# A change to a kernel

A Trainium2 kernel in raw Bass. Each change is traced through the code before it is run; then its result is given, and at the end why.

## The inputs

From the reference program:

~~~python
D_MODEL = 1024
BATCH = 1
SEQ = 2048
DEPTH = 2
N_META = 16
BLOCK = 128
ROPE_THETA = 10000.0
NORM_EPS = 1e-6
NEG_INF = -1e30
A_HEADS = 16
A_KV_HEADS = 2
A_HEAD_DIM = D_MODEL // A_HEADS
A_GROUP = A_HEADS // A_KV_HEADS
A_WINDOW = 128
A_Q_W = A_HEADS * A_HEAD_DIM
A_KV_W = A_KV_HEADS * A_HEAD_DIM
A_QKV = A_Q_W + 2 * A_KV_W
B_HEADS = 16
B_NOPE = 64
B_ROPE = 32
B_V = 64
B_Q_RANK = D_MODEL // 4
B_KV_RANK = D_MODEL // 8
B_IN = B_Q_RANK + B_KV_RANK + B_ROPE
N_GROUPS = 4
EXPERTS_PER_GROUP = 8
N_EXPERTS = N_GROUPS * EXPERTS_PER_GROUP
TOP_K = 2
D_EXPERT = D_MODEL // 4
MOE_BLOCK = 128
N_A_LAYERS = (DEPTH + 1) // 2
N_B_LAYERS = DEPTH // 2
kernel_name = "hybrid_swa_sink_mla_hier_moe_meta"
_drawn_inputs = setup_inputs
def setup_inputs(seed: int = 0) -> dict:
    key = jax.random.key(seed)
    ks = iter(jax.random.split(key, 32))
    f32 = jnp.float32
    def nrm(shape):
        return jax.random.normal(next(ks), shape, f32)
    def dense(shape, fan_in):
        return nrm(shape) * (fan_in ** -0.5)
    def gain(shape):
        return 1.0 + 0.02 * nrm(shape)
    return {
        "x": nrm((BATCH, SEQ, D_MODEL)),
        "meta_tokens": nrm((N_META, D_MODEL)),
        "attn_norm": gain((DEPTH, D_MODEL)),
        "ffn_norm": gain((DEPTH, D_MODEL)),
        "final_norm": gain((D_MODEL,)),
        "a_w_qkv": dense((N_A_LAYERS, D_MODEL, A_QKV), D_MODEL),
        "a_b_qkv": 0.02 * nrm((N_A_LAYERS, A_QKV)),
        "a_sinks": 0.5 * nrm((N_A_LAYERS, A_HEADS)),
        "a_w_o": dense((N_A_LAYERS, A_Q_W, D_MODEL), A_Q_W),
        "a_b_o": 0.02 * nrm((N_A_LAYERS, D_MODEL)),
        "b_w_in": dense((N_B_LAYERS, D_MODEL, B_IN), D_MODEL),
        "b_q_norm": gain((N_B_LAYERS, B_Q_RANK)),
        "b_kv_norm": gain((N_B_LAYERS, B_KV_RANK)),
        "b_w_uq": dense((N_B_LAYERS, B_Q_RANK, B_HEADS * (B_NOPE + B_ROPE)), B_Q_RANK),
        "b_w_ukv": dense((N_B_LAYERS, B_KV_RANK, B_HEADS * (B_NOPE + B_V)), B_KV_RANK),
        "b_w_o": dense((N_B_LAYERS, B_HEADS * B_V, D_MODEL), B_HEADS * B_V),
        "moe_w_group": dense((DEPTH, D_MODEL, N_GROUPS), D_MODEL),
        "moe_b_group": 0.01 * nrm((DEPTH, N_GROUPS)),
        "moe_w_router": dense((DEPTH, D_MODEL, N_EXPERTS), D_MODEL),
        "moe_b_router": 0.01 * nrm((DEPTH, N_EXPERTS)),
        "moe_w_gate": dense((DEPTH, N_EXPERTS, D_MODEL, D_EXPERT), D_MODEL),
        "moe_w_up": dense((DEPTH, N_EXPERTS, D_MODEL, D_EXPERT), D_MODEL),
        "moe_w_down": dense((DEPTH, N_EXPERTS, D_EXPERT, D_MODEL), D_EXPERT),
    }
def setup_inputs(seed=0):
    import zlib
    import numpy as np
    out = dict(_drawn_inputs(seed))
    spreads = {}
    factors = {'final_norm': 2.877,
     'a_sinks': 6.854,
     'b_q_norm': 5.696,
     'b_kv_norm': 6.176,
     'moe_b_group': 3.599}
    for name, (base, spread) in spreads.items():
        noise = np.random.default_rng([zlib.crc32(name.encode()), seed]).standard_normal(out[name].shape)
        drawn = base * np.exp(spread * noise) if base else spread * noise
        out[name] = __import__('jax').numpy.asarray(drawn.astype(out[name].dtype))
    for name, factor in factors.items():
        out[name] = (out[name] * factor).astype(out[name].dtype)
    return out
~~~

## The kernel

This version passes the check below. Parts that the changes do not touch are left out, as marked.

~~~python
import math
from contextlib import ExitStack
import concourse.bass as bass
import numpy as np
from concourse import mybir
F32 = mybir.dt.float32
F32R = mybir.dt.float32r
BF16 = mybir.dt.bfloat16
I32 = mybir.dt.int32
U32 = mybir.dt.uint32
ALU = mybir.AluOpType
ACT = mybir.ActivationFunctionType
AX = mybir.AxisListType
P = 128
D = 1024
DC = D // P
SEQ = 2048
META = 16
NT = 1 + SEQ // P
ROWS = NT * P
EPS = 1e-6
MASKED = -1e30
HEADS, HD = 16, 64
QW, KVW = HEADS * HD, 2 * HD
QKV = QW + 2 * KVW
BAND = META + 2 * P
A_SCALE = HD ** -0.5
QR, KVR, ROPE = D // 4, D // 8, 32
B_IN = QR + KVR + ROPE
QD = HD + ROPE
B_SCALE = QD ** -0.5
KEYS = META + SEQ
# ... lines 33 to 37 left out
STRIDE = CAP + OVER * P
# ... lines 39 to 69 left out
def over_steps(eng, first, last, loop_from, loop_to, body, unroll=2):
# ... lines 71 to 78 left out
class Space:
# ... lines 80 to 85 left out
    def sb(self, name, shape, dt=F32):
        return self.ctx.enter_context(self.nc.sbuf_tensor(f"{self.tag}_{name}", shape, dt))
    def ps(self, name, shape, dt=F32):
        return self.ctx.enter_context(self.nc.psum_tensor(f"{self.tag}_{name}", shape, dt))
    def sem(self, name):
        self.taken.append(self.nc.alloc_semaphore(f"{self.tag}_{name}"))
# ... lines 92 to 102 left out
def attention_a(nc, io, dram):
    with ExitStack() as ctx:
# ... lines 105 to 108 left out
        GW = [512, 512, QKV - 1024]
# ... lines 110 to 128 left out
        k_hi, k_lo = s.sb("k_hi", [P, 4, BAND], F32R), s.sb("k_lo", [P, 4, BAND], F32R)
# ... lines 130 to 134 left out
        pT = s.sb("pT", [P, 3, 4 * P])
# ... lines 136 to 146 left out
        PRJ = s.ps("PRJ", [P, 512])
        S = s.ps("S", [P, 2, 2, 512])
        PT = s.ps("PT", [P, 2, 512])
        O = s.ps("O", [P, 512])
# ... lines 151 to 162 left out
        added = s.sem("added")
# ... lines 164 to 169 left out
        masked = s.sem("masked")
        exped = s.sem("exped")
# ... lines 172 to 188 left out
        with nc.Block() as block:
            @block.sync
            def _(sp):
# ... lines 192 to 222 left out
                for k in range(4):
                    for g in range(2):
                        at = META * (2 * k + g)
                        sp.dma_start(vmeta[at:at + META, k, HD * g:HD * g + HD], v[0:META, 0, HD * g:HD * g + HD]).then_inc(vm_ready, 16)
# ... lines 227 to 233 left out
                for b in range(2):
                    sp.wait_ge(o_out[b], 16 * ((NT + 1 - b) // 2))
            @block.gpsimd
            def _(pool):
# ... lines 238 to 244 left out
                def norm(n):
                    pool.wait_ge(squared, n + 1)
                    if n >= 2:
                        pool.wait_ge(added, 3 * (n - 2) + 3)
# ... lines 249 to 264 left out
                def scale(H):
# ... lines 266 to 272 left out
                    nc.gpsimd.tensor_tensor(pmeta[:, H % 2, :].rearrange("p (h k) -> p h k", k=META), heads[:, :, 0:META],
                                            by.unsqueeze(2).to_broadcast([P, 8, META]), ALU.mult).then_inc(scaled, 1)
                    pool.drain()
                for n in range(NT):
# ... lines 277 to 282 left out
                    pool.wait_ge(added, 3 * n + 2)
# ... lines 284 to 287 left out
                    nc.gpsimd.tensor_tensor(qr[:, 0:QW].rearrange("p (h g d) -> p g h d", g=2, d=HD),
                                            qk[:, n % 2, 0:QW].rearrange("p (g h d) -> p g h d", g=2, d=HD),
                                            rot[:, 0:QW].rearrange("p (g h d) -> p g h d", g=2, d=HD), ALU.add).then_inc(roped, 1)
                    if n >= 1 and live(n + 1):
                        norm(n + 1)
                    pool.wait_ge(added, 3 * n + 3)
# ... lines 294 to 299 left out
            def _(act):
# ... lines 301 to 318 left out
                def raise_k(n):
# ... lines 320 to 327 left out
                    nc.scalar.copy(k_hi[:, n % 4, META + P:BAND], PRJ[:, 0:P]).then_inc(qk_high, 1)
# ... lines 329 to 339 left out
                for c in range(DC):
                    act.wait_ge(w_in[c % NS], 16 * (c // NS + 1))
                    nc.scalar.activation(w_hi[:, c, :], staged[c % NS], ACT.Copy, scale=gcol[:, c:c + 1]).then_inc(w_high, 1)
# ... lines 343 to 347 left out
                for q in range(NP + 6):
                    n, k = divmod(q, PAIRS)
                    job(n, k)
                    if q < NP:
                        H, i = divmod(q, 4)
                        act.wait_ge(masked, q + 1)
# ... lines 354 to 359 left out
                        for g in range(2):
                            last = nc.scalar.activation(prob[:, H % 3, i, g, :], z[:, q % 2, g, :], ACT.Exp, bias=negmax[:, H % 2, 2 * i + g:2 * i + g + 1],
                                                        scale=-1.0, accum_out=psum_row[:, H % 2, 2 * i + g:2 * i + g + 1])
                        last.then_inc(exped, 1)
                        if i == 3:
                            act.wait_ge(sink_in, H + 1)
                            nc.scalar.activation(sexp[:, H % 2, :], sarg[:, H % 2, :], ACT.Exp).then_inc(sink_exped, 1)
                    u = q - 6
                    if 0 <= u < NP:
                        H, i = divmod(u, 4)
                        if i % 2:
# ... lines 371 to 373 left out
                            nc.scalar.copy(pT[:, u % 3, :], PT[:, 1, :]).then_inc(copied_act, 1)
# ... lines 375 to 377 left out
            def _(dve):
# ... lines 379 to 382 left out
                def add(n, g):
# ... lines 384 to 387 left out
                    to, r = slice(512 * g, 512 * g + min(GW[g], QW + KVW - 512 * g)), rstd[:, n % 2:n % 2 + 1]
# ... lines 389 to 393 left out
                    last.then_inc(added, 1)
# ... lines 395 to 398 left out
                def lower_k(n):
# ... lines 400 to 405 left out
                    nc.vector.tensor_tensor(k_lo[:, n % 4, META + P:BAND], PRJ[:, 0:P], last, ALU.subtract).then_inc(qk_low, 1)
# ... lines 407 to 417 left out
                def denominators(H):
                    dve.wait_ge(sink_exped, H + 1)
                    dve.wait_ge(exped, 4 * H + 4)
                    if H >= 2:
                        dve.wait_ge(scaled, 3 * (H - 2) + 3)
                    nc.vector.tensor_tensor(den[:, H % 2, :], psum_row[:, H % 2, :], sexp[:, H % 2, :], ALU.add).then_inc(totalled, 1)
                    dve.drain()
                    nc.vector.reciprocal(rden[:, H % 2, :, :].rearrange("p i g -> p (i g)"), den[:, H % 2, :]).then_inc(den_ready, 1)
                def keep_o(H):
# ... lines 427 to 430 left out
                    nc.vector.tensor_copy(oT[:, n % 2, 512 * b:512 * b + 512], O[:, :]).then_inc(o_ready, 1)
# ... lines 432 to 447 left out
                for q in range(NP + 8):
# ... lines 449 to 451 left out
                    if q < NP:
                        H, i = divmod(q, 4)
                        dve.wait_ge(scored, q + 1)
                        if q >= 2:
                            dve.wait_ge(exped, q - 1)
                        for g in range(2):
                            j = 2 * i + g
                            last = nc.vector.tensor_tensor_reduce(out=z[:, q % 2, g, :], in0=S[:, q % 2, g, 0:BAND], in1=mask[:, min(n, 2), :],
                                                                  scale=-A_SCALE, scalar=negsinks[:, 2 * k + g:2 * k + g + 1], op0=ALU.add, op1=ALU.min,
                                                                  accum_out=negmax[:, H % 2, j:j + 1])
                        last.then_inc(masked, 1)
                        if i == 3:
                            dve.drain()
                            nc.vector.tensor_tensor(sarg[:, H % 2, :], psinks[:, 8 * (H % 2):8 * (H % 2) + 8], negmax[:, H % 2, :], ALU.add).then_inc(sink_in, 1)
# ... lines 466 to 469 left out
                    if 0 <= u < NP:
                        H, i = divmod(u, 4)
                        if i % 2 == 0:
# ... lines 473 to 475 left out
                            nc.vector.tensor_copy(pT[:, u % 3, :], PT[:, 0, :]).then_inc(copied_dve, 1)
# ... lines 477 to 482 left out
            def _(pe):
                pe.wait_ge(early, 32)
                def flip_x(n, b):
                    if n >= 1 and b == 0:
                        pe.wait_ge(added, 3 * n)
# ... lines 488 to 496 left out
                def project(n, g):
# ... lines 498 to 501 left out
                    else:
                        pe.wait_ge(added, 3 * n + g)
                    to, w = PRJ[:, 0:GW[g]], slice(512 * g, 512 * g + GW[g])
# ... lines 505 to 511 left out
                def flip_q(n, b):
                    pe.wait_ge(roped, 2 * n + 1)
                    if live(n + 1):
                        pe.wait_ge(added, 3 * (n + 1) + 1 + b)
# ... lines 516 to 536 left out
                for q in range(NP + 7):
                    n, k = divmod(q, PAIRS)
                    if q < NP:
# ... lines 540 to 543 left out
                        if q >= 2:
                            pe.wait_ge(masked, q - 1)
# ... lines 546 to 592 left out
def project_and_route(nc, io, dram, keep, layer):
    with ExitStack() as ctx:
# ... lines 595 to 597 left out
        skip = 0 if first else 1
# ... lines 599 to 612 left out
        tri = s.sb("tri", [P, 2 * P], BF16)
# ... lines 614 to 661 left out
        cleared = s.sem("cleared")
# ... lines 663 to 687 left out
        with nc.Block() as block:
            @block.sync
            def _(sp):
                def weights(c):
                    if c >= 4:
                        sp.wait_ge(w_split, c - 3)
                    if first:
                        for g in range(2):
                            at = QW // 2 * g + HD * c
                            sp.dma_start(wo[HD * g:HD * g + HD, c % 4, :], io["a_w_o"][0, at:at + HD, :]).then_inc(w_in[c % 4], 16)
                    else:
                        sp.dma_start(wo[:, c % 4, :], io["b_w_o"][0, P * c:P * c + P, :]).then_inc(w_in[c % 4], 16)
                def lists():
# ... lines 701 to 707 left out
                    sp.dma_start(tri[:, :], io["ones_tri"]).then_inc(consts, 16)
                    sp.dma_start(dram["slot"].rearrange("(p n) a -> p n a", p=P), free[:, :, :]).then_inc(cleared, 16)
                    if first:
                        sp.dma_start(dram["xn"][ROWS:ROWS + P, :], zero[:, :]).then_inc(cleared, 16)
                        for k in range(2):
                            sp.dma_start(dram["y"][P * k:P * k + P, :], zero[:, :]).then_inc(cleared, 16)
                def load(i):
# ... lines 715 to 722 left out
                    elif i.turn is None and i.c == 0:
                        sp.dma_start(res[0:META, 0, :], io["meta_tokens"]).then_inc(res_in[0], 16)
# ... lines 725 to 754 left out
            def _(pool):
# ... lines 756 to 764 left out
                def bias(i):
                    pool.wait_ge(res_in[i.slot], (i.uses + 1) * 16)
                    nc.gpsimd.tensor_tensor(res[:, i.slot, :], res[:, i.slot, :], bo[:, :], ALU.add).then_inc(biased, 1)
                def step(i):
# ... lines 769 to 779 left out
                    if j.turn is None and j.c == -1:
# ... lines 781 to 783 left out
                        pool.wait_ge(cleared, 16 * NCLEAR)
# ... lines 785 to 834 left out
            def _(dve):
# ... lines 836 to 847 left out
                def route(j):
# ... lines 849 to 887 left out
                    nc.vector.tensor_tensor(both[:, j.slot, :], hot[:, j.slot, 0, :], hot[:, j.slot, 1, :], ALU.add).then_inc(chosen, 1)
# ... lines 889 to 912 left out
                def step(i):
# ... lines 914 to 924 left out
                    if i.live(T):
                        for b in range(2):
# ... lines 927 to 934 left out
                            nc.vector.tensor_tensor(h[:, i.slot, 512 * b:512 * b + 512], PR[:, b, :], res[:, i.slot, 512 * b:512 * b + 512],
                                                    ALU.add).then_inc(h_ready, 1)
# ... lines 937 to 948 left out
            def _(pe):
# ... lines 950 to 978 left out
                def step(i):
# ... lines 980 to 995 left out
                    if k.live(T):
# ... lines 997 to 1000 left out
                        nc.tensor.matmul(RK[:, EXPERTS:2 * EXPERTS], tri[:, P:2 * P], both[:, k.slot, :], start=True, stop=True).then_inc(ranked, 1)
# ... lines 1002 to 1004 left out
def experts(nc, io, dram, keep, layer):
    with ExitStack() as ctx:
# ... lines 1007 to 1036 left out
        G = s.ps("G", [P, 2, 512])
        U = s.ps("U", [P, 2, 512])
        Y = s.ps("Y", [P, 2, 512])
# ... lines 1040 to 1065 left out
        with nc.Block() as block:
            @block.sync
            def _(sp):
# ... lines 1069 to 1074 left out
                def step(e):
# ... lines 1076 to 1090 left out
                    if layer == 1 and (e.c in (2, 3, 4, 5) if e.turn is None else e.c == 6):
                        t = (e.c + 4) if e.turn is None else e.turn
                        at = slice(t, t + 1) if e.turn is None else bass.ds(t, 1)
# ... lines 1094 to 1104 left out
            def _(pool):
                def gather(e):
# ... lines 1107 to 1110 left out
                    pool.indirect_dma_start(x[:, e.slot4, :], None, dram["xn"],
                                            bass.IndirectOffsetOnAxis(ap=grow[:, e.slot4, 0:1], axis=0)).then_inc(x_in[e.slot4], 16)
                    pool.indirect_dma_start(xr[:, e.slot4, :], None, xn_parts,
                                            bass.IndirectOffsetOnAxis(ap=grow[:, e.slot4, 1:2], axis=0)).then_inc(xr_in[e.slot4], 16)
                def step(e):
# ... lines 1116 to 1121 left out
                    if f.live(EXPERTS):
# ... lines 1123 to 1126 left out
                        pool.indirect_dma_start(dram["y"], bass.IndirectOffsetOnAxis(ap=prow[:, f.slot4, 0:1], axis=0),
                                                y[:, f.slot, :], None, bounds_check=2 * ROWS - 1, oob_is_err=False).then_inc(y_out[f.slot], 16)
                        pool.indirect_dma_start(y_parts, bass.IndirectOffsetOnAxis(ap=prow[:, f.slot4, 1:2], axis=0),
                                                yr[:, f.slot, :], None, bounds_check=QN * 2 * ROWS - 1, oob_is_err=False).then_inc(y_out[f.slot], 16)
# ... lines 1131 to 1134 left out
            def _(act):
                def step(e):
# ... lines 1137 to 1148 left out
                    if f.live(EXPERTS):
# ... lines 1150 to 1152 left out
                        nc.scalar.activation(act_g[:, f.slot, :, :].rearrange("p c t -> p (c t)"), G[:, f.slot, 0:FC * CAP], ACT.Silu).then_inc(silued, 1)
# ... lines 1154 to 1253 left out
            def _(pe):
                pe.wait_ge(consts, 32)
                def step(e):
# ... lines 1257 to 1285 left out
                    if g.live(EXPERTS):
                        pe.wait_ge(d_split, g.count(1, 1))
                        pe.wait_ge(h_ready, g.count(1, 1))
                        for b in range(2):
                            if g.after(1):
                                pe.wait_ge(y_act if b else y_dve, g.count(2 if b else 1, 0))
                            for k in range(FC):
                                hi, lo = h_hi[:, g.slot, k, :], h_lo[:, g.slot, k, :]
                                w = slice(512 * b, 512 * b + 512)
                                to = Y[:, (b + g.c) % 2, :]
# ... lines 1296 to 1306 left out
def combine_and_project_b(nc, io, dram, keep):
    with ExitStack() as ctx:
# ... lines 1309 to 1337 left out
        kpeT = s.sb("kpeT", [ROPE, 2, P])
# ... lines 1339 to 1341 left out
        kT = s.sb("kT", [P, 2, DC, P])
# ... lines 1343 to 1377 left out
        with nc.Block() as block:
            @block.sync
            def _(sp):
# ... lines 1381 to 1402 left out
                def step(i):
# ... lines 1404 to 1407 left out
                    if j.live():
# ... lines 1409 to 1411 left out
                        for a in range(2):
                            sp.dma_start(dram["kT"].rearrange("(c a) d t -> a d c t", a=2)[a][:, :, columns(j)],
                                         kT[HD * a:HD * a + HD, j.slot, :, 0:n]).then_inc(k_out[j.slot], 16)
                        sp.wait_ge(cT_ready, j.count(1, 1))
                        sp.dma_start(dram["kpeT"][:, columns(j)], kpeT[:, j.slot, 0:n]).then_inc(k_out[j.slot], 16)
                        sp.wait_ge(v_act, j.count(1, 1))
                        sp.wait_ge(v_dve, j.count(1, 1))
                        values = v[:, j.slot, :].rearrange("p (h d) -> p h d", d=HD)
# ... lines 1420 to 1427 left out
                        for to, at, end in pieces:
                            sp.dma_start(to, values[at:end]).then_inc(v_out[j.slot], 16)
# ... lines 1430 to 1491 left out
            def _(act):
# ... lines 1493 to 1502 left out
                def step(i):
# ... lines 1504 to 1513 left out
                    if j.live():
# ... lines 1515 to 1517 left out
                        nc.scalar.copy(kT[:, j.slot, 0:4, :].rearrange("p c t -> p (c t)"), B[:, 4, :]).then_inc(k_act, 1)
# ... lines 1519 to 1540 left out
                    if k.live():
                        for a in (0, 2):
# ... lines 1543 to 1545 left out
                            nc.scalar.copy(qT[:, k.slot, 4 * a:4 * a + 4, :].rearrange("p c t -> p (c t)"), B[0:QD, 4 + a, :]).then_inc(qT_act, 1)
# ... lines 1547 to 1552 left out
            def _(dve):
# ... lines 1554 to 1582 left out
                def step(i):
# ... lines 1584 to 1601 left out
                    if j.live():
                        dve.wait_ge(kp, j.count(2, 2))
                        nc.vector.tensor_copy(kT[:, j.slot, 4:8, :].rearrange("p c t -> p (c t)"), B[:, 5, :]).then_inc(k_dve, 1)
# ... lines 1605 to 1613 left out
                    if k.live():
                        for a in (1, 3):
# ... lines 1616 to 1618 left out
                            nc.vector.tensor_copy(qT[:, k.slot, 4 * a:4 * a + 4, :].rearrange("p c t -> p (c t)"), B[0:QD, 4 + a, :]).then_inc(qT_dve, 1)
# ... lines 1620 to 1635 left out
            def _(pe):
# ... lines 1637 to 1641 left out
                def step(i):
# ... lines 1643 to 1651 left out
                    if j.live():
# ... lines 1653 to 1655 left out
                        for b in range(2):
                            if j.after(2):
                                pe.wait_ge(qT_dve if b else qT_act, j.back(2).count(2, 1))
                            for cc in range(4):
                                at = P * (4 * b + cc)
# ... lines 1661 to 1707 left out
def attention_b(nc, io, dram):
    PAIRS = HEADS // 2
    CK = 4
    NG = (NT - 1) // 4
    RING = 6
# ... lines 1713 to 1717 left out
    units = []
    for p in range(PAIRS):
        for g in range(NG):
            units += [(p, g, b) for b in range(4 * g + 5)]
    NU = len(units)
    PU = NU // PAIRS
    opens = {(p, g): U for U, (p, g, b) in reversed(list(enumerate(units)))}
    closes = {(p, g): U for U, (p, g, b) in enumerate(units)}
    scans = []
    for p in range(PAIRS):
        for g in range(NG):
            for t in tiles_of(g):
                scans += [(p, g, t, c) for c in range(len(chunks_of(t)))]
    work = {U: [] for U in range(-1, NU + 8)}
    taken = 0
    for U in range(-1, NU):
        while taken < len(scans) and taken < (6 if U < 0 else min(U + 22, 2 * U + 9)):
            scan = scans[taken]
            work[U].append(("scan", *scan))
            taken += 1
            if taken == len(scans) or scans[taken][:2] != scan[:2]:
                p, g = scan[:2]
                at = work[U] if U < 0 else work[U + 1]
                at.append(("reduce", p, g))
# ... lines 1742 to 1748 stand in the diff
    shift_count = {job[1:]: k + 1 for k, job in enumerate(shifts)}
    with ExitStack() as ctx:
        s = Space(nc, ctx, "ab")
        ident = s.sb("ident", [P, P])
        identb = s.sb("identb", [P, P], BF16)
        mask = s.sb("mask", [P, P], BF16)
# ... lines 1755 to 1761 stand in the diff
        mx = s.sb("mx", [P, 2, NT, NG + 1])
        m = s.sb("m", [P, 2, NT])
        den = s.sb("den", [P, 2, 512])
        o = s.sb("o", [P, 2, 512])
        S = s.ps("S", [P, 2, 512])
        O = s.ps("O", [P, 2, 512])
        W = s.ps("W", [P, 2, 2, 512])
        consts = s.sem("consts")
        cleared = s.sem("cleared")
        raw_in = s.sems("raw_in", 2)
        first_in = s.sems("first_in", NG)
        v_in = s.sems("v_in", 2)
        high, low = s.sem("high"), s.sem("low")
        filled, emptied = s.sem("filled"), s.sem("emptied")
        m_ready = s.sem("m_ready")
        shifted = s.sem("shifted")
        scored = s.sem("scored")
        exped = s.sem("exped")
        summed = s.sem("summed")
        added = s.sem("added")
        o_ready = s.sem("o_ready")
        o_out = s.sems("o_out", 2)
# ... lines 1784 to 1792 stand in the diff
            g, kind, h = i // 4, i // 2 % 2, i % 2
            if kind == 0:
                cols = slice(P * (4 * g + 1), P * (4 * g + 5))
                return q_hi[0:QD, p % 2, h, cols], q_lo[0:QD, p % 2, h, cols]
            cols = slice(META + 512 * g if g else 0, META + 512 * (g + 1))
            r = QD if p < 2 else HD
            return k_hi[0:r, p % 2, h, cols], k_lo[0:r, p % 2, h, cols]
        with nc.Block() as block:
            @block.sync
# ... lines 1802 to 1807 stand in the diff
                def load(p):
                    b = p % 2
# ... lines 1810 to 1818 stand in the diff
                    load_v(p)
                oT = dram["oT"].rearrange("(n r) d -> r n d", r=P)
                def load_first(g):
                    qs, ks = slice(P * (4 * g + 1), P * (4 * g + 5)), slice(META + 512 * g if g else 0, META + 512 * (g + 1))
                    for h in range(2):
                        sp.dma_start(q_lo[:, 0, h, qs].bitcast(F32), dram["qT"][h][:, qs]).then_inc(first_in[g], 16)
                        sp.dma_start(k_lo[0:HD, 0, h, ks].bitcast(F32), dram["kT"][h][:, ks]).then_inc(first_in[g], 16)
                        sp.dma_start(k_lo[HD:QD, 0, h, ks].bitcast(F32), dram["kpeT"][:, ks]).then_inc(first_in[g], 16)
                load_first(0)
                sp.dma_start(identb[:, :], io["identb"]).then_inc(consts, 16)
                sp.dma_start(mask[:, :], io["mask_b"]).then_inc(consts, 16)
                sp.dma_start(ident[:, :], io["ident"]).then_inc(consts, 16)
                sp.dma_start(maskT[:, :], io["mask_bT"]).then_inc(consts, 16)
                load_first(1)
                load_v(0)
                for g in range(2, NG):
                    load_first(g)
                load(1)
                for U in range(-1, NU + 8):
                    if U >= PU and U % PU == 0 and U // PU + 1 < PAIRS:
                        load(U // PU + 1)
                    for kind, p, *at in work[U]:
                        if kind == "divide":
                            g = at[0]
                            sp.wait_ge(o_ready, NG * p + g + 1)
                            sp.dma_start(oT[:, 4 * g + 1:4 * g + 5, P * p:P * p + P],
                                         o[:, g % 2, :].rearrange("r (n t) -> r n t", t=P)).then_inc(o_out[g % 2], 16)
                for b in range(2):
                    sp.wait_ge(o_out[b], 16 * PAIRS * NG // 2)
            @block.gpsimd
            def _(pool):
                nc.gpsimd.memset(mx[:, :, :, :], -3e38)
                nc.gpsimd.memset(ones[:, :], 1.0)
                pool.drain()
# ... lines 1853 to 1858 stand in the diff
                    pool.wait_ge(high, 16 * p + i + 1)
                    nc.gpsimd.tensor_tensor(lo, lo.bitcast(F32), hi.bitcast(F32), ALU.subtract).then_inc(low, 1)
# ... lines 1861 to 1876 stand in the diff
                for U in range(NU):
                    p, u = divmod(U, PU)
                    add(U)
                    if p == 0 and u in (0, 1, 2, 3, 5, 6, 7, 8, 14, 15, 16, 17):
                        lower(0, 4 + (0, 1, 2, 3, 5, 6, 7, 8, 14, 15, 16, 17).index(u))
                    begin = 10 if p else 13
                    if p + 1 < PAIRS and u >= begin and (u - begin) % 2 == 0 and u < begin + 32:
                        lower(p + 1, (u - begin) // 2)
            @block.scalar
            def _(act):
                def raise_(p, i):
                    hi, lo = split_piece(p, i)
                    if p == 0:
                        act.wait_ge(first_in[i // 4], 16 * 6)
                    else:
                        act.wait_ge(raw_in[p % 2], raw_count(p))
                    nc.scalar.copy(hi, lo.bitcast(F32)).then_inc(high, 1)
                for i in range(8):
# ... lines 1895 to 1907 stand in the diff
                    begin = 4 if p else 12
                    if p + 1 < PAIRS and begin <= u < begin + 8:
                        for i in range(2):
                            raise_(p + 1, 2 * (u - begin) + i)
            @block.vector
            def _(dve):
                dve.wait_ge(cleared, 1)
# ... lines 1915 to 1924 left out
                def shift(j, p, g):
                    dve.wait_ge(filled, j + 1)
                    cols = slice(P * (4 * g + 1), P * (4 * g + 5))
                    nc.vector.tensor_scalar(q_hi[QD:QD + 1, p % 2, :, cols], W[QD:QD + 1, j % 2, :, :], -1.0, None, ALU.mult).then_inc(shifted, 1)
                    dve.drain().then_inc(emptied, 1)
                def divide(j, p, g):
                    G = NG * p + g
                    dve.wait_ge(filled, j + 1)
                    dve.wait_ge(summed, closes[p, g] + 1)
                    if G >= 2:
                        dve.wait_ge(o_out[g % 2], 16 * (G // 2))
                    nc.vector.reciprocal(den[:, g % 2, :], W[:, j % 2, 0, :]).then_inc(emptied, 1)
                    dve.drain()
                    nc.vector.tensor_tensor(o[:, g % 2, :], O[:, g % 2, :], den[:, g % 2, :], ALU.mult).then_inc(o_ready, 1)
                for U in range(-1, NU + 8):
                    for job in work[U]:
                        kind, *at = job
                        if kind == "scan":
                            scan(index[job], *at)
                        if kind == "reduce":
                            reduce(*at)
                        if kind == "shift":
                            shift(index[job], *at)
                        if kind == "divide":
                            divide(index[job], *at)
            @block.tensor
            def _(pe):
                pe.wait_ge(consts, 16 * 4)
# ... lines 1953 to 1961 stand in the diff
                        pe.wait_ge(low, 16 * p + 4 * (g + 1))
                        pe.wait_ge(shifted, shift_count[p, g])
                    diagonal = b >= 4 * g
# ... lines 1965 to 1978 stand in the diff
                        pe.wait_ge(emptied, j - 1)
                def scan(j, p, g, t, c):
                    lo, n = chunks_of(t)[c]
                    pe.wait_ge(high, 16 * p + 4 * (g + 1))
                    room(j)
                    diagonal = c == len(chunks_of(t)) - 1
                    for h in range(2):
                        last = nc.tensor.matmul(W[:, j % 2, h, 0:n], q_hi[0:QD, p % 2, h, P * t:P * t + P], k_hi[0:QD, p % 2, h, lo:lo + n],
                                                start=True, stop=not diagonal)
                    if diagonal:
                        d = min(P, n)
                        for h in range(2):
                            last = nc.tensor.matmul(W[:, j % 2, h, n - d:n], identb[:, :], mask[:, 0:d], start=False, stop=True)
                    last.then_inc(filled, 1)
                def shift(j, p, g):
                    pe.wait_ge(m_ready, NG * p + g + 1)
# ... lines 1995 to 1999 left out
                    last.then_inc(filled, 1)
                def divide(j, p, g):
                    G = NG * p + g
                    pe.wait_ge(added, closes[p, g] + 1)
                    room(j)
                    for h in range(2):
                        last = nc.tensor.matmul(W[HD * h:HD * h + HD, j % 2, 0, :], ones[:, :], acc[:, G % 2, h, :], start=True, stop=True)
# ... lines 2007 to 2020 stand in the diff
                    if 0 <= U < NU:
                        score(U)
                    for job in work[U]:
                        kind, *at = job
                        if kind == "scan":
                            scan(index[job], *at)
                        if kind == "shift":
# ... lines 2028 to 2035 stand in the diff
    extra = keep["extra"]
    def entry(at, most):
        return nc.values_load(extra[0:1, at], min_val=0, max_val=most)
    n = entry(slice(0, 1), BEYOND)
    with nc.If(n > 0):
        with nc.Fori(0, BEYOND // 8) as o:
            with nc.If(n > o * 8):
                with nc.Fori(0, 8) as i:
                    at = o * 8 + i
                    with nc.If(n > at):
                        e = entry(bass.ds(at + 1, 1), EXPERTS - 1)
                        start = entry(bass.ds(at + (1 + BEYOND), 1), EXPERTS * STRIDE)
                        expert_block(nc, io, dram, layer, e, start)
def expert_block(nc, io, dram, layer, e, start):
    with ExitStack() as ctx:
# ... lines 2051 to 2062 left out
        G = s.ps("G", [P, 512])
        U = s.ps("U", [P, 512])
        Y = s.ps("Y", [P, 2, 512])
# ... lines 2066 to 2070 left out
        with nc.Block() as block:
# ... lines 2072 to 2081 left out
            def _(pool):
                pool.wait_ge(slot_in, 16)
                pool.indirect_dma_start(x[:, :], None, dram["xn"], bass.IndirectOffsetOnAxis(ap=slot[:, 0:1], axis=0)).then_inc(x_in, 16)
                pool.wait_ge(y_ready, 2)
                pool.indirect_dma_start(dram["y"], bass.IndirectOffsetOnAxis(ap=slot[:, 1:2], axis=0), y[:, :], None,
                                        bounds_check=2 * ROWS - 1, oob_is_err=False).then_inc(y_out, 16)
                pool.wait_ge(y_out, 16)
            @block.scalar
            def _(act):
# ... lines 2091 to 2094 left out
                nc.scalar.activation(act_g[:, :, :].rearrange("p c t -> p (c t)"), G[:, 0:FC * P], ACT.Silu).then_inc(silued, 1)
# ... lines 2096 to 2127 left out
def finish(nc, io, dram, keep, out):
    with ExitStack() as ctx:
# ... lines 2130 to 2151 left out
        with nc.Block() as block:
# ... lines 2153 to 2186 left out
            def _(dve):
# ... lines 2188 to 2198 left out
                def scale(t):
# ... lines 2200 to 2211 left out
    dram = {}
    def scratch(name, shape, dt=F32):
        dram[name] = nc.dram_tensor(f"scratch_{name}", shape, dt, kind="Internal").ap()
# ... lines 2215 to 2241 left out
def shape_constants():
# ... lines 2243 to 2245 left out
    def table(dim):
        inv = (1.0 / (np.float32(10000.0) ** (np.arange(0, dim, 2, dtype=np.float32) / np.float32(dim)))).astype(np.float32)
        ang = (pos.reshape(-1, 1) * inv[None, :]).astype(np.float32)
        cos, sin = np.cos(ang).astype(np.float32), np.sin(ang).astype(np.float32)
        return np.concatenate([cos, cos, -sin, sin], axis=1)
    bf = np.dtype("bfloat16")
    q, k = np.arange(P)[:, None], np.arange(P)[None, :]
    mask = np.full((3, P, BAND), MASKED, np.float32)
    mask[1:, :, 0:META] = 0
    mask[2, :, META:META + P] = np.where(k > q, 0, MASKED)
    mask[:, :, META + P:] = np.where(k <= q, 0, MASKED)
    pad = (np.arange(ROWS) >= META) & (np.arange(ROWS) < P)
    info = np.zeros((ROWS, 7), np.float32)
    info[:, 0] = 1 - pad
    info[:, 1] = np.where(pad, EXPERTS * STRIDE + np.arange(ROWS) % P, 0)
    info[:, 2] = np.where(pad, EXPERTS * STRIDE + P + np.arange(ROWS) % P, 0)
    info[:, 3] = info[:, 5] = np.arange(ROWS)
    info[:, 4], info[:, 6] = 2 * np.arange(ROWS), 2 * np.arange(ROWS) + 1
    return {
        "ident": np.eye(P, dtype=np.float32),
        "identb": np.eye(P).astype(bf),
        "cs_a": table(HD),
        "cs_b": table(ROPE),
        "mask_a": mask.reshape(3 * P, BAND),
        "mask_b": np.where(k <= q, 0, MASKED).astype(bf),
        "mask_bT": np.where(q <= k, 0, MASKED).astype(bf),
        "ones_tri": np.concatenate([(q < k).astype(np.float32), np.ones((P, P), np.float32)], axis=1).astype(bf),
        "quarter": (np.arange(P, dtype=np.float32) // (CAP - P)).astype(np.float32).reshape(P, 1),
        "iota": np.tile(np.arange(EXPERTS, dtype=np.float32), (P, 1)),
        "base": np.tile(np.arange(EXPERTS, dtype=np.float32) * STRIDE, (P, 1)),
        "info": info.reshape(NT, P, 7).transpose(1, 0, 2).reshape(P, 7 * NT),
    }
def kernel(**inputs):
    import concourse.bacc as bacc
    from concourse.bass_utils import run_bass_kernel_spmd as run
    nc = bacc.Bacc("TRN2", target_bir_lowering=False, num_devices=1)
    arrays = {name: np.ascontiguousarray(inputs[name]) for name in INPUTS}
    arrays["x"] = arrays["x"].reshape(SEQ, D)
    arrays["gain_a"] = np.ascontiguousarray(arrays["attn_norm"][0].reshape(DC, P).T)
    router = np.concatenate([arrays["moe_w_group"], arrays["moe_w_router"]], axis=2)
    arrays["router"] = np.ascontiguousarray(router.reshape(2, DC, P, -1).transpose(0, 2, 1, 3).reshape(2, P, -1))
# ... lines 2287 to 2293 left out
~~~

## The check

Each version is built for the chip and then run in the instruction-level simulator with its race detector on. The run must end, and the outputs must be finite and agree with the reference within bounds. A version can fail by a data race, a semaphore race, a deadlock, NaN or inf, wrong values, a read of memory that it has not written, or a refusal by the build. The simulator fills memory that was never written with NaN and refuses most reads of bytes that still belong to an earlier tile. The race detector takes semaphore waits and drains, with what follows from them, as order. Queue order serves between TensorE's matmuls and transposes, except in the row-tile case below; on another engine it does not order a compute instruction's write after an earlier compute instruction's read, whatever the distance. It also counts as data races, when nothing orders them, two engines on one PSUM bank and 32-partition quadrant, reads included; two matmuls from different row tiles of one tiling mode into one bank and quadrant; and two Pool instructions in which different Q7 cores both read or both write the same 16 partitions, the cores being counted from each operand's start partition. A wait on an engine's compute instruction covers its earlier compute instructions. Most reads of SBUF or PSUM bytes last written under another tensor's name are refused, padding included.

## Change 1, to the kernel above

~~~diff
--- before.py
+++ after.py
@@ -1742,7 +1742,7 @@
                 at.append(("shift", p, g))
                 assert U < 0 or U + 1 < opens[p, g]
     for (p, g), U in closes.items():
-        work[U + 4].append(("divide", p, g))
+        work[U + 4 + (3 - U) % 4].append(("divide", p, g))
     jobs = [(U, job) for U in range(-1, NU + 8) for job in work[U] if job[0] != "reduce"]
     index = {job: j for j, (U, job) in enumerate(jobs)}
     shifts = [job for U, job in jobs if job[0] == "shift"]
@@ -1755,7 +1755,7 @@
         maskT = s.sb("maskT", [P, P], BF16)
         ones = s.sb("ones", [P, HD])
         q_hi, q_lo = s.sb("q_hi", [QD + 1, 2, 2, ROWS], F32R), s.sb("q_lo", [QD, 2, 2, ROWS], F32R)
-        k_hi, k_lo = s.sb("k_hi", [QD + 1, 2, 2, KEYS], F32R), s.sb("k_lo", [QD, 2, 2, KEYS], F32R)
+        k_hi, k_lo = s.sb("k_hi", [QD + 1, 2, 2, ROWS], F32R), s.sb("k_lo", [QD, 2, 2, ROWS], F32R)
         v = s.sb("v", [P, 2, 2, NT, HD])
         pT = s.sb("pT", [P, RING, 2, 512])
         acc = s.sb("acc", [P, 2, 2, 512])
@@ -1784,9 +1784,6 @@
         def width(U):
             p, g, b = units[U]
             return 512 - max(0, P * (b - 4 * g) - META)
-        def depth(U):
-            p, g, b = units[U]
-            return P if b < 4 * g + 4 else META
         def raw_count(p):
             return 16 * (6 * (p % 2) + 4 * (p // 2))
         def split_piece(p, i):
@@ -1802,6 +1799,8 @@
             def _(sp):
                 def load_v(p):
                     b = p % 2
+                    if p < 2:
+                        sp.wait_ge(cleared, p + 1)
                     for h in range(2):
                         sp.dma_start(v[:, b, h, 0:NT - 1, :], dram["v"][2 * p + h, :, 0:NT - 1, :]).then_inc(v_in[b], 16)
                         sp.dma_start(v[0:META, b, h, NT - 1, :], dram["v"][2 * p + h, 0:META, NT - 1, :]).then_inc(v_in[b], 16)
@@ -1810,9 +1809,9 @@
                     if p >= 2:
                         sp.wait_ge(scored, 2 * PU * (p - 1))
                     for h in range(2):
-                        sp.dma_start(k_lo[0:HD, b, h, :].bitcast(F32), dram["kT"][2 * p + h]).then_inc(raw_in[b], 16)
+                        sp.dma_start(k_lo[0:HD, b, h, 0:KEYS].bitcast(F32), dram["kT"][2 * p + h]).then_inc(raw_in[b], 16)
                         if p < 2:
-                            sp.dma_start(k_lo[HD:QD, b, h, :].bitcast(F32), dram["kpeT"]).then_inc(raw_in[b], 16)
+                            sp.dma_start(k_lo[HD:QD, b, h, 0:KEYS].bitcast(F32), dram["kpeT"]).then_inc(raw_in[b], 16)
                         sp.dma_start(q_lo[:, b, h, P:ROWS].bitcast(F32), dram["qT"][2 * p + h][:, P:ROWS]).then_inc(raw_in[b], 16)
                     if p >= 2:
                         sp.wait_ge(summed, PU * (p - 1))
@@ -1853,6 +1852,11 @@
                 for b in range(2):
                     for h in range(2):
                         nc.gpsimd.memset(k_hi[QD:QD + 1, b, h, :].bitcast(F32), 1.0)
+                        pool.drain()
+                        nc.gpsimd.memset(k_hi[0:QD, b, h, KEYS:ROWS].bitcast(F32), 0.0)
+                        nc.gpsimd.memset(k_lo[:, b, h, KEYS:ROWS].bitcast(F32), 0.0)
+                        nc.gpsimd.memset(v[:, b, h, NT - 1, :], 0.0)
+                        pool.drain()
                     pool.drain().then_inc(cleared, 1)
                 def lower(p, i):
                     hi, lo = split_piece(p, i)
@@ -1861,16 +1865,16 @@
                     pool.drain()
                 def add(U):
                     p, g, b = units[U]
-                    G, n, r = (NG * p + g) % 2, width(U), depth(U)
+                    G, n = (NG * p + g) % 2, width(U)
                     pool.wait_ge(exped, 2 * U + 2)
-                    to = acc[0:r, G, :, 512 - n:512]
+                    to = acc[:, G, :, 512 - n:512]
                     if U == opens[p, g]:
                         if NG * p + g >= 2:
                             before = (p, g - 2) if g >= 2 else (p - 1, g + 2)
                             pool.wait_ge(filled, index[("divide", *before)] + 1)
-                        nc.gpsimd.tensor_copy(to, pT[0:r, U % RING, :, 0:n]).then_inc(added, 1)
+                        nc.gpsimd.tensor_copy(to, pT[:, U % RING, :, 0:n]).then_inc(added, 1)
                     else:
-                        nc.gpsimd.tensor_tensor(to, to, pT[0:r, U % RING, :, 0:n], ALU.add).then_inc(added, 1)
+                        nc.gpsimd.tensor_tensor(to, to, pT[:, U % RING, :, 0:n], ALU.add).then_inc(added, 1)
                     pool.drain()
                 for i in range(4):
                     lower(0, i)
@@ -1895,13 +1899,13 @@
                     raise_(0, i)
                 for U in range(NU):
                     p, u = divmod(U, PU)
-                    n, r = width(U), depth(U)
+                    n = width(U)
                     if U >= RING:
                         act.wait_ge(summed, U - RING + 1)
                         act.wait_ge(added, U - RING + 1)
                     for h in range(2):
                         act.wait_ge(scored, 2 * U + h + 1)
-                        nc.scalar.activation(pT[0:r, U % RING, h, 0:n], S[0:r, h, 0:n], ACT.Exp, scale=B_SCALE).then_inc(exped, 1)
+                        nc.scalar.activation(pT[:, U % RING, h, 0:n], S[:, h, 0:n], ACT.Exp, scale=B_SCALE).then_inc(exped, 1)
                     if p == 0 and u < 4:
                         for i in range(2):
                             raise_(0, 8 + 2 * u + i)
@@ -1953,9 +1957,9 @@
                 pe.wait_ge(cleared, 1)
                 def score(U):
                     p, g, b = units[U]
-                    n, r = width(U), depth(U)
+                    n = width(U)
                     at = P * (4 * g + 5) - n
-                    kb = slice(P * b, P * b + r)
+                    kb = slice(P * b, P * b + P)
                     if U == opens[1, 0]:
                         pe.wait_ge(cleared, 2)
                     if U == opens[p, g]:
@@ -1965,14 +1969,14 @@
                     skip = META if b == 4 * g else 0
                     m = min(n, P - skip)
                     for h in range(2):
-                        to, qs = S[0:r, h, 0:n], slice(at, at + n)
+                        to, qs = S[:, h, 0:n], slice(at, at + n)
                         if U >= 1:
                             pe.wait_ge(exped, 2 * U + h - 1)
                         nc.tensor.matmul(to, k_hi[:, p % 2, h, kb], q_hi[:, p % 2, h, qs], start=True, stop=False)
                         nc.tensor.matmul(to, k_hi[0:QD, p % 2, h, kb], q_lo[:, p % 2, h, qs], start=False, stop=False)
                         last = nc.tensor.matmul(to, k_lo[:, p % 2, h, kb], q_hi[0:QD, p % 2, h, qs], start=False, stop=not diagonal)
                         if diagonal:
-                            last = nc.tensor.matmul(S[0:r, h, 0:m], identb[:, 0:r], maskT[:, skip:skip + m], start=False, stop=True)
+                            last = nc.tensor.matmul(S[:, h, 0:m], identb[:, :], maskT[:, skip:skip + m], start=False, stop=True)
                         last.then_inc(scored, 1)
                 def room(j):
                     if j >= 2:
@@ -2007,14 +2011,14 @@
                     last.then_inc(filled, 1)
                 def attend(U):
                     p, g, b = units[U]
-                    n, r, G = width(U), depth(U), NG * p + g
+                    n, G = width(U), NG * p + g
                     pe.wait_ge(exped, 2 * U + 2)
                     if U == opens[p, g]:
                         pe.wait_ge(v_in[p % 2], 64 * (p // 2 + 1))
                         if G >= 2:
                             pe.wait_ge(o_ready, G - 1)
                     for h in range(2):
-                        last = nc.tensor.matmul(O[HD * h:HD * h + HD, G % 2, 512 - n:512], v[0:r, p % 2, h, b, :], pT[0:r, U % RING, h, 0:n],
+                        last = nc.tensor.matmul(O[HD * h:HD * h + HD, G % 2, 512 - n:512], v[:, p % 2, h, b, :], pT[:, U % RING, h, 0:n],
                                                 start=(U == opens[p, g]), stop=(U == closes[p, g]), skip_group_check=True)
                     last.then_inc(summed, 1)
                 for U in range(-1, NU + 8):
@@ -2028,8 +2032,8 @@
                             shift(index[job], *at)
                         if kind == "divide":
                             divide(index[job], *at)
-                    if U % 2:
-                        for V in (U - 2, U - 1):
+                    if U % 4 == 3:
+                        for V in range(U - 4, U):
                             if 0 <= V < NU:
                                 attend(V)
 def experts_beyond(nc, io, dram, keep, layer):
~~~

### Trace

1. The diff, in order.
 - `divide` jobs move from `U + 4` to `U + 4 + (3 - U) % 4`.
 - `k_hi`, `k_lo` widen from KEYS (2064) to ROWS (2176) columns.
 - `depth` goes away.
 - `load_v` waits on `cleared` for p < 2.
 - The k loads are cut to `0:KEYS`.
 - Pool zeroes the k padding columns and `v[:, b, h, NT - 1, :]`.
 - `add`, the Exp, `score` and `attend` use 128 partitions instead of r.
 - `attend` goes in batches of four at `U % 4 == 3`.

2. Divide placement. The groups have 5, 9, 13 and 17 units, so PU = 44 and NU = 352. Closes for p = 0 are 4, 13, 26, 43, and the jobs land at 11, 19, 31, 47. The last close, 351, lands at 355, and `work` has keys to 359. No key is missing.

3. Is a divide ahead of its own attend a deadlock? For close 43 the job sits in iteration 47, where TensorE runs `divide` and only then attends 43 to 46. TensorE's divide waits on `added` 44 and `room(j)`, neither of which needs attend(43). The Vector divide waits on `summed` 44, and TensorE reaches that attend because divides are appended last to `work[47]`. The next `room(j+1)` is behind the attends. This closes.

4. Does the ring of six hold batches of four? Take score(U) with U = 4k+3. It needs exp(U-1), which waits on `summed` U-6 = 4k-3. Attends through 4k-2 were issued at iteration 4k-1, so `summed` reaches 4k-1. For U = 47 that is 41 needed against 43 available. The attends at 47 need exp(46), which needs `summed` 41. No cycle.

5. Do the later divides block an opening? add(49) waits for the divide of (0, 3) at iteration 47. Score(47) needs exp(46), hence `added` 41, which Pool has passed. add(58) waits for the divide at 55, and score(55) needs `added` 49, which is reached before add(58). On TensorE, the opening attend(49), in iteration 51, waits on `o_ready` 4, given by the divide at 47. The opening attend(14), in iteration 15, waits on `o_ready` 1 from iteration 11. These close. SP at U = 44 waits on `summed` 44, reached at iteration 47 with the pair-1 loads already issued.

6. Space. q_hi, q_lo, k_hi and k_lo take 34816 bytes each, 139264 together. v is 17408, pT 24576, acc 8192, den and o 8192, and mx, m and constants under 2.5 KiB. The sum is near 200000 bytes, below the about 208 KiB usable by the Trainium skill's SBUF page. The growth of 3584 bytes fits.

7. Padding. Block b = 16 reads k columns 2048:2176. The columns 2064:2176 of both k tensors are zeroed in partitions 0:96, and row 96 gets 1.0 over the full width. TensorE waits on `cleared` 1 before scoring and on 2 at `opens[1, 0]`. The tail of v is zeroed in all 128 partitions before its DMA, which SP orders by `cleared`. The memsets at start partition 96 and at start 0 are separated by `pool.drain()`. Written before read, and ordered.

8. Values of the full-depth last block. At b = 4g+4, n = 512 - 496 = 16 and skip = 0, so m = 16. `maskT` is 0 where partition <= column and -1e30 otherwise. Partitions 16 to 127 are masked for all 16 columns, so Exp gives 0 there. Finite k contents do not change the sum. For g < 3, however, these partitions correspond to real keys of the next group.

9. Who writes those next-group keys, and does score wait for them? Take p = 0, g = 0, b = 4, so U = 4. Now `kb = slice(P * b, P * b + P)` is 512:640, where before it was 512:528. `split_piece` gives group 0 the k columns 0:528 and group 1 the columns 528:1040, as pieces i = 6 (h = 0) and 7 (h = 1). The new read takes 528:640 from pieces 6 and 7.

10. Is the raw and high data there? Scans for group 1 wait on `high` 8. Group 0 has four tiles, and up to nine scans are taken by U = 0, so by iteration 4 a group 1 scan has been issued on any chunk count up to two per tile. `high` 8 means `raise_(0, 6)` and `raise_(0, 7)` are done, and their inputs landed by `first_in[1]`. So the bytes of k_hi are written and ordered, and k_lo holds at least raw data.

11. Is `lower` ordered before score(4)? `score` waits only at an opening, with `pe.wait_ge(low, 16 * p + 4 * (g + 1))`. At U = 0 that is `low` >= 4. The next such wait is `low` >= 8 at U = 5, one unit too late. Pool issues `lower(0, 6)` after add(2) and `lower(0, 7)` after add(3). Each is `tensor_tensor(lo, lo, hi, SUBTRACT)`, writing `k_lo[0:96, 0, h, 528:1040]`. Score(4) reads `k_lo[:, 0, h, 512:640]` as stationary operand.

12. Can another chain supply that order? Score(4) waits on `exped` 7 and 8, which is exp(3). ACT waits on `added` only from U = 6, so nothing from Pool later than `low` 4 comes with exp(3). Attends at iteration 3 wait on `exped` and `v_in`. The shift and scan jobs go through Vector, whose printed lines wait on `filled` and `cleared`; the `scan` and `reduce` bodies are left out, but their inputs are W and mx rather than k_lo. The first divide, which waits on `added`, is now at iteration 11. add(3) itself waits for `exped` 8, so `lower(0, 7)` starts at about the time score(4) is released. Nothing printed orders the pair. Different engines get their order from semaphores alone, as the Trainium skill's architecture overview states.

13. A second place. At g = 1, U = 13, the read 1024:1152 includes 1040:1152 of pieces 10 and 11, lowered after add(7) and add(8). Exp(12) waits on `added` 7, meaning add(0) to add(6), and the last `low` wait was 8. That pair is unordered too.

14. Weighing. The batching, ring, padding and space close. The masked keys keep values right even when the race picks raw or lowered data. The forecast is a report of Pool's write of `k_lo` columns from 528 against TensorE's read in score(4), on every schedule, because the detector goes by waits and none covers it.

Verdict before the run: it fails with a data race (chance of passing: 4 in 100).

### Result

The version failed with a data race.

~~~text
RaceCondition: Single-core race (core 0)
READ(ab_k_lo) without proper synchronization with prior op WRITE(ab_k_lo) which is Pool instruction #752, but this READ is only synchronized with Pool instructions through #746.
Prior Instruction I-15027 :  PL TensorTensor wait:S[ab_high]>=7 out=[dt.float32r@ab_k_lo_set+528:[[8704, 96], [1, 512]]] in=[dt.float32@ab_k_lo_set+528:[[8704, 96], [1, 512]], dt.float32@ab_k_hi_set+528:[[8704, 96], [1, 512]]] op=AluOpType.subtract  update:S[ab_low]++1
Current Instruction I-20057 :  PE Matmult out=[dt.float32@ab_S_set:[[1024, 128], [1, 16]]] in=[dt.float32r@ab_q_hi_set+624:[[8704, 96], [1, 16]], dt.float32r@ab_k_lo_set+512:[[8704, 96], [1, 128]]] start_tensor_calc=False stop_tensor_calc=False tile_size=(128, 128) tile_position=(0, 0) 
Prior Instruction Traceback:
  File
~~~

## Trying a fix

Step 11 found it. The write waiting on `ab_high` 7 is `lower(0, 6)`, from column 528; the matmul reading 128 columns from 512 is score(4). A wait on the next group's `low` count must cover every closing block with g below 3, step 13's included.

~~~diff
--- before.py
+++ after.py
@@ -1966,4 +1966,6 @@
                         pe.wait_ge(low, 16 * p + 4 * (g + 1))
                         pe.wait_ge(shifted, shift_count[p, g])
+                    if b == 4 * g + 4 and g + 1 < NG:
+                        pe.wait_ge(low, 16 * p + 4 * (g + 2))
                     diagonal = b >= 4 * g
                     skip = META if b == 4 * g else 0
~~~

For p = 0 the new waits are `low` 8, 12 and 16 before scores 4, 13 and 26. For these, Pool reaches the counts after add(3), add(8) and add(15), none of which needs those scores, so no cycle forms. Later pairs are lowered one pair ahead. Each `low` also follows its `high`, covering `k_hi`. No space is added. The remaining risk is a second fault in the padding or the batches of four, and both trace clean. Chance of passing: 88 in 100.

The patched version passed the check.

The pass confirms that the added `low` wait cures the fault. It takes back no line of the change, but gives up overlap of score(4) with `lower(0, 7)`. "must cover every closing block with g below 3" is too wide. ACT's `added` waits already order U = 26 and the closing blocks of later pairs, leaving U = 4 and 13. U = 13 was not tested alone. The patched version was not run on a chip.

## Why change 1 failed

The deciding rule, from the code and the message, is that a wait orders only the increments it counts and what precedes them, and the openings' `low` counts stop at the pieces of their own group. Before the change, `depth(U)` protected these lines: it kept the short last block at 16 keys, inside those pieces.

On a chip the access is unordered too, but the code makes it harmless. ACT raises pieces 0 to 7 before its first Exp, so raw data has landed. Raw or lowered values are finite, and rows 16 to 127 get -1e30, so Exp gives 0 (not run).

The trace in hindsight. Steps 9 and 11 decided it, and the report and the patched version's pass bear them out. Step 10 leaned on the left-out `chunks_of`. The printed `for i in range(8)` of `raise_` before ACT's unit loop orders the k_hi read without it, through `exped` 7. Step 12 left the `scan` and `reduce` bodies open; the report settles that they gave no order. Step 13's second place recounts correctly but is not named by the message; the patched version orders it with `low` >= 12. Step 14's remark that values stay right when the race picks either data was not tested.

To carry over. When a short block is padded to full depth, check which producer piece owns the extra columns and whether the consumer's existing waits cover its write, directly or through another engine. A mask protects the values only while the masked operands are finite, and it does not order the access.
